# A change to a kernel

A Trainium2 kernel in raw Bass. Each change is traced through the code before it is run; then its result is given, and at the end why.

## The inputs

From the reference program:

~~~python
D_MODEL = 1024
BATCH = 1
SEQ = 1024
DEPTH = 1
DEC_BATCH = 8
DEC_SEQ = 1
PAST_LEN = 8192
PAGE_SIZE = 128
N_META = 16
MIX_WIDTH = D_MODEL
CONV_CH = MIX_WIDTH // 2
CONV_WIDTH = 3
RET_HEADS = 4
QK_DIM = (MIX_WIDTH // 2) // RET_HEADS
V_DIM = (MIX_WIDTH // 2) // RET_HEADS
RET_WIDTH = RET_HEADS * V_DIM
CHUNK = 128
D_FF = 4 * D_MODEL
ROPE_BASE = 10000.0
EPS = 1e-6
IN_WIDTHS = (CONV_CH, CONV_CH, CONV_CH, RET_HEADS * QK_DIM, RET_HEADS * QK_DIM, RET_WIDTH, RET_WIDTH)
IN_TOTAL = sum(IN_WIDTHS)
SPLITS = tuple(int(s) for s in np.cumsum(IN_WIDTHS)[:-1])
kernel_name = "hymba_conv_retention_decode_step"
_drawn_inputs = setup_inputs
def setup_inputs(seed: int = 0) -> dict:
    key = jax.random.key(seed)
    ks = jax.random.split(key, 16)
    f32 = jnp.float32
    return {
        "x_prompt": jax.random.normal(ks[0], (BATCH, SEQ, D_MODEL), f32),
        "x_sample": jax.random.normal(ks[1], (DEC_BATCH, DEC_SEQ, D_MODEL), f32),
        "cache_conv": jax.random.normal(ks[2], (DEPTH, DEC_BATCH, CONV_WIDTH - 1, CONV_CH), f32),
        "state_ret": 0.5 * jax.random.normal(ks[3], (DEPTH, DEC_BATCH, RET_HEADS, QK_DIM, V_DIM), f32),
        "meta_tokens": jax.random.normal(ks[4], (N_META, D_MODEL), f32),
        "norm_mix": 1.0 + 0.02 * jax.random.normal(ks[5], (DEPTH, D_MODEL), f32),
        "w_in": jax.random.normal(ks[6], (DEPTH, D_MODEL, IN_TOTAL), f32) * D_MODEL ** -0.5,
        "conv_w": jax.random.normal(ks[7], (DEPTH, CONV_WIDTH, CONV_CH), f32) * CONV_WIDTH ** -0.5,
        "w_out": jax.random.normal(ks[8], (DEPTH, MIX_WIDTH, D_MODEL), f32) * MIX_WIDTH ** -0.5,
        "norm_mlp": 1.0 + 0.02 * jax.random.normal(ks[9], (DEPTH, D_MODEL), f32),
        "w_up": jax.random.normal(ks[10], (DEPTH, D_MODEL, D_FF), f32) * D_MODEL ** -0.5,
        "w_down": jax.random.normal(ks[11], (DEPTH, D_FF, D_MODEL), f32) * D_FF ** -0.5,
        "norm_final": 1.0 + 0.02 * jax.random.normal(ks[12], (D_MODEL,), f32),
    }
def setup_inputs(seed=0):
    import zlib
    import numpy as np
    out = dict(_drawn_inputs(seed))
    spreads = {}
    factors = {'norm_mlp': 3.573, 'norm_final': 2.859}
    for name, (base, spread) in spreads.items():
        noise = np.random.default_rng([zlib.crc32(name.encode()), seed]).standard_normal(out[name].shape)
        drawn = base * np.exp(spread * noise) if base else spread * noise
        out[name] = __import__('jax').numpy.asarray(drawn.astype(out[name].dtype))
    for name, factor in factors.items():
        out[name] = (out[name] * factor).astype(out[name].dtype)
    return out
~~~

## The kernel

This version passes the check below. Parts that the changes do not touch are left out, as marked.

~~~python
from contextlib import ExitStack
import concourse.bass as bass
import numpy as np
from concourse import mybir
from concourse.alu_op_type import AluOpType as ALU
F32 = mybir.dt.float32
F32R = mybir.dt.float32r
ACT = mybir.ActivationFunctionType
P = 128
D = 1024
META = 16
SEQ = 1024
SAMPLES = 8
PAST = 8192
HEADS = 4
DFF = 4 * D
EPS = 1e-6
DK = 128
KT = D // P
PROMPT = META + SEQ
COLS = PROMPT + SAMPLES
# ... lines 22 to 27 stand in the diff
INUNITS = 6
CH = D // 2
SCALE = float(DK) ** -0.5
U0, C0, B0, Q0, K0, V0, G0 = (4 * i for i in range(7))
GMIX, GMLP, CW, CACHE = 0, KT, 2 * KT, 2 * KT + 12
PROWS = CACHE + SAMPLES * 2 * 4
GAM, GAMP, KDEC, KDECT = range(4)
G_IN = XT
G_HEAD = INUNITS * NT
G_OUT = G_IN + HEADS * G_HEAD
U_IN = KT
U_OUT = U_IN + HEADS * INUNITS
LOADS_OUT = [1 + 2 * HEADS] * 3 + [1]
HALF = (COLS - META) // 2
TQ = HALF // 2
# ... lines 43 to 46 left out
A_OP = ((0, 0), 1, (0, 1), 2, 0, (1, 1), 3)
BANK = (0, 1, 0, 1, 2, 1, 2)
# ... lines 49 to 65 left out
    c0 = META + HALF * half
# ... lines 67 to 97 left out
def program(nc, io):
    ctx = ExitStack()
    with ctx:
        place = [16512]
        def at(name, shape, dt, offset):
            return nc.alloc_sbuf_tensor_at(name, [P, *shape], dt, offset=offset)
        def region(size):
            here = place[0]
            place[0] = here + -(-size // 32) * 32
            assert place[0] <= 229344, place[0]
            return here
        def sem(name):
            return ctx.enter_context(nc.semaphore(name))
        W4 = 4 * COLS
# ... lines 112 to 122 left out
        k_rot = at("k_rot", [COLS], F32, o + XT * CH * 4)
# ... lines 124 to 129 left out
        OP = 4 * 4 * HALF
# ... lines 131 to 133 left out
        w2 = region(4 * 4096)
# ... lines 135 to 138 left out
        t = region(3 * W4 + XT * P * 4 + 2 * 4096)
        x_raw = at("x_raw", [3, D], F32, t)
        cu = at("cu", [COLS], F32, t)
        u_n = at("u_n", [COLS], F32, t + W4)
        o_tok = at("o_tok", [CHUNKS, P], F32, t + 2 * W4)
        q_dec = at("q_dec", [COLS], F32, t + 2 * W4 + XT * P * 4)
        state = at("state", [SAMPLES, P], F32, t + 3 * W4 + XT * P * 4)
        v_bc = at("v_bc", [SAMPLES, P], F32, t + 3 * W4 + XT * P * 4 + 4096)
        r1, r2 = region(8 * (START[0] + TW)), region(8 * (START[0] + TW))
        rot1 = at("rot1", [2, START[0] + TW], F32, r1)
# ... lines 149 to 158 stand in the diff
        hsc = at("hsc", [HEADS, 8], F32, region(128))
        ident_at = region(512)
        ident = at("ident", [P], F32, ident_at)
        ones = at("ones", [P], F32, region(512))
        prm = at("prm", [PROWS], F32, region(4 * PROWS))
        small = at("small", [104], F32, region(416))
        eps = small[:, 0:1]
        ssq_x, std_x, rstd_x = small[:, 1:10], small[:, 10:19], small[:, 19:28]
        ms_o, std_o, rstd_o = small[:, 28:38], small[:, 38:48], small[:, 48:58]
# ... lines 168 to 173 stand in the diff
        S_NEXT = S_LAST + 4 * 2 * HALF
        assert S_NEXT + 4 * HALF <= ident_at
        OP_HI = (z0, a + 2 * OP, a, y, z0 + 2 * OP, y + 2 * OP, o)
        OP_LO = (z0 + OP, a + 3 * OP, a + OP, y + OP, z0 + 3 * OP, y + 3 * OP, o + OP)
# ... lines 178 to 181 left out
        r_all = at("r_all", [2, HALF], F32, S_LAST)
        b_one = at("b_one", [HALF], F32, S_NEXT)
        up_raw = [at(f"up_raw{s}", [2, KT, P], F32, w + 8192 * (1 - s)) for s in range(2)]
        o2 = o + 2 * OP
# ... lines 186 to 190 left out
        std_row = [at("std_row0", [2, TQ], F32, o2 + 12288), at("std_row1", [2, TQ], F32, O_END)]
        std_col = at("std_col", [12], F32, S_NEXT + 2080)
        h_in = at("h_in", [4, HALF], F32, w)
        dn_raw = [at("dn_raw0", [4, 2, P], F32, w + OP), at("dn_raw1", [4, 2, P], F32, o2 + 12288)]
        dn_s = [at(f"dn_s{i}", [2, P], F32, w + OP + 4096 + 1024 * i if i < 3 else S_NEXT) for i in range(4)]
        assert OP + 4096 + 3072 <= 16384
        a1 = at("a1", [4, HALF], F32, o2)
        def mid_place(par, j, lo):
            at_q = 7 * par + j
            return (OP_LO if lo else OP_HI)[at_q // 2] + OP // 2 * (at_q % 2)
# ... lines 201 to 207 stand in the diff
                return SLOT[i // 2] + 2048 * (i % 2)
            if n == 1:
                return SECOND[i]
# ... lines 211 to 213 left out
        gain_f = at("gain_f", [D], F32, FREE[11])
        y_out = [at(f"y_out{s}", [D], F32, FREE[(12, 13, 9, 10)[s]]) for s in range(4)]
# ... lines 216 to 223 left out
            row, half = ACC[n][which]
            return hid[:, row, META + HALF * half:META + HALF * half + HALF]
        h_dram = nc.dram_tensor("h_dram", (P, KT, COLS - META), F32, kind="Internal").ap()
# ... lines 227 to 232 stand in the diff
        MAIN = bank[0:3]
        O_B, SC_B, KT_B, S_B, SMP_B = bank[3:8]
# ... lines 235 to 242 stand in the diff
        xT_done, xhi_done, xlo_done = sem("xT_done"), sem("xhi_done"), sem("xlo_done")
        ssqx_done, stdx_done, rstdx_done = sem("ssqx_done"), sem("stdx_done"), sem("rstdx_done")
        rx_moved, pack_ready = sem("rx_moved"), sem("pack_ready")
        rope_ready = sem("rope_ready")
        w_gained, w_high, w_ready = sem("w_gained"), sem("w_high"), sem("w_ready")
        main_done, main_read = sem("main_done"), sem("main_read")
# ... lines 249 to 254 stand in the diff
        smp_done, smp_read = sem("smp_done"), sem("smp_read")
        silu_done, vtail_ready = sem("silu_done"), sem("vtail_ready")
# ... lines 257 to 263 stand in the diff
        up_in, up_sums, up_high, up_ready = [sem("up_in0"), sem("up_in1")], sem("up_sums"), sem("up_high"), sem("up_ready")
        up_done, s1_done, x_copied, up_read = sem("up_done"), sem("s1_done"), sem("x_copied"), sem("up_read")
        up_scaled, mid_set, mid_sums = sem("up_scaled"), sem("mid_set"), sem("mid_sums")
        first_saved, rest_saved = [sem(f"first_saved{i}") for i in range(2)], [sem(f"rest_saved{i}") for i in range(2)]
        c22_saved, c21_saved = [sem(f"c22_saved{i}") for i in range(2)], [sem(f"c21_saved{i}") for i in range(2)]
        dn_in, dn_sums, dn_high, dn_ready = [sem("dn_in0"), sem("dn_in1")], sem("dn_sums"), sem("dn_high"), sem("dn_ready")
        dn_done, dn_read, a1_copied = sem("dn_done"), sem("dn_read"), sem("a1_copied")
        mid_in, mid_high, mid_ready = [sem(f"mid_in{j}") for j in range(7)], sem("mid_high"), sem("mid_ready")
        h_back, closed, gathered = [sem(f"h_back{i}") for i in range(4)], sem("closed"), sem("gathered")
        fT_done, fsq_done, fstd_done, frstd_done, f_ready = (sem(n) for n in (
            "fT_done", "fsq_done", "fstd_done", "frstd_done", "f_ready"))
        dve_own, passed = sem("dve_own"), sem("passed")
        def stores(passes, parity):
            return 16 * ((passes + 1 - parity) // 2)
        def wait_alone(engine, semaphore, value):
            engine.wait_ge(semaphore, value)
            engine.sem_inc(passed, 1)
        w_in_t = io["w_in"][0].rearrange("(k p) n -> p k n", p=P)
# ... lines 282 to 285 left out
        IN_TILES = [K0, Q0, U0, C0, G0, B0]
# ... lines 287 to 298 left out
        def unit(slot, ktiles):
            return w_raw[:, slot, :].rearrange("p (k n) -> p k n", k=ktiles)
        block = ctx.enter_context(nc.Block())
        @block.sync
        def _(sp):
            def load_x(i):
# ... lines 305 to 308 left out
                if i == 0:
                    sp.dma_start(x_raw[:, s, 0:CH], xp[0:P, 0:CH]).then_inc(x_half, 16)
                    sp.dma_start(ident[:, :], io["ident"]).then_inc(ident_in, 16)
                    sp.dma_start(unit(0, 2)[:, 0:1, :], w_in_t[:, 0:1, V0 * P:(V0 + 4) * P]).then_inc(wv_first, 16)
                    sp.dma_start(x_raw[:, s, CH:D], xp[0:P, CH:D]).then_inc(x_in[s], 16)
                    sp.dma_start(unit(0, 2)[:, 1:2, :], w_in_t[:, 1:2, V0 * P:(V0 + 4) * P]).then_inc(raw_in[0], 16)
# ... lines 315 to 320 left out
            def load_v(u):
                sp.dma_start(unit(u, 2), w_in_t[:, 2 * u:2 * u + 2, V0 * P:(V0 + 4) * P]).then_inc(raw_in[u], 16)
# ... lines 323 to 325 left out
            sp.dma_start(prm_raw[GMLP:GMLP + KT, :], io["norm_mlp"].rearrange("l (k p) -> (l k) p", p=P)).then_inc(prm_in, 16)
            sp.dma_start(prm_raw[CW:CW + 12, :], io["conv_w"].rearrange("l r (c p) -> (l r c) p", p=P)).then_inc(prm_in, 16)
            sp.dma_start(prm_raw[CACHE:PROWS, :], io["cache_conv"].rearrange("l b r (c p) -> (l b r c) p", p=P)).then_inc(prm_in, 16)
# ... lines 329 to 332 left out
            sp.dma_start(cosr[:, :], io["cos_t"]).then_inc(tab_in, 16)
            sp.dma_start(sinr[:, :], io["sin_t"]).then_inc(tab_in, 16)
            sp.dma_start(mask[:, :, :], io["mask_t"]).then_inc(tab_in, 16)
# ... lines 336 to 351 stand in the diff
            def load_up(u):
                for i in range(2):
                    c0 = P * (u + UNITS * i)
                    sp.dma_start(up_raw[u % 2][:, i, :, :], w_up_t[:, :, c0:c0 + P]).then_inc(up_in[u % 2], 16)
            def save_h(n):
                sp.wait_ge(h_done, 3 * n + 3)
                sp.dma_start(h_dram[:, n, :], hid[:, n, META:COLS]).then_inc(h_saved[n], 16)
# ... lines 359 to 370 left out
            for t in range(2):
                sp.wait_ge(std2_done, t + 1)
                sp.dma_start(s_dram.rearrange("(l t c) -> t l c", l=2, t=2)[t:t + 1, :, :], std_row[t][0:1, :, :]).then_inc(r_moved, 16)
            sp.wait_ge(r_moved, 32)
            sp.dma_start(std_col[0:86, :], s_dram.rearrange("(p c) -> p c", c=12)).then_inc(r_moved, 16)
# ... lines 376 to 382 stand in the diff
                sp.dma_start(m_dram[q, :, j, :], hid_half(j, 0)).then_inc((first_saved, c22_saved, c21_saved)[which][q % 2], 16)
            def store_sums(q):
                sp.wait_ge(mid_sums, 4 * q + 4)
# ... lines 386 to 449 left out
            for wi in range(NW):
# ... lines 451 to 458 left out
                        load_h(n + 1, i)
                if b > 1:
                    load_mids(wi)
# ... lines 462 to 468 stand in the diff
                if l is None:
                    for half in range(2):
                        r0 = HALF * half + c0
                        sp.dma_start(io["y_prompt"][0, r0:r0 + n, :], y[n * half:n * half + n, :]).then_inc(y_stored[i % 4], 16)
                elif l and c1 == HALF:
                    sp.dma_start(io["y_prompt"][0, HALF + c0:SEQ, :], y[0:n - SAMPLES, :]).then_inc(y_stored[i % 4], 16)
                    sp.dma_start(io["y_sample"].rearrange("b s d -> (b s) d"), y[n - SAMPLES:n, :]).then_inc(y_stored[i % 4], 16)
                elif i == len(FINAL) - 1:
                    r0 = HALF * l + c0
                    sp.dma_start(io["y_prompt"][0, r0:r0 + n, 0:CH], y[0:n, 0:CH]).then_inc(y_stored[i % 4], 16)
                else:
                    r0 = HALF * l + c0
                    sp.dma_start(io["y_prompt"][0, r0:r0 + n, :], y[0:n, :]).then_inc(y_stored[i % 4], 16)
# ... lines 482 to 484 left out
            sp.wait_ge(state_out, 16 * HEADS + 16)
            sp.wait_ge(S_out, 16 * HEADS + 16)
        @block.gpsimd
        def _(pool):
            g = nc.gpsimd
            def gain(slot, loaded, gtile, ktiles=KT, k0=0):
                pool.wait_ge(raw_in[slot], loaded)
# ... lines 492 to 497 left out
            pool.wait_ge(tab_in, 80)
# ... lines 499 to 587 left out
            def down_low(wi, i):
                n = dn_slot(wi)
                src = dn_raw[wi % 2][:, 2 * A_OP[i][0] + A_OP[i][1], :, :] if i in (0, 2, 5) else dn_s[A_OP[i]][:, :, :]
                pool.wait_ge(dn_high, 7 * wi + i + 1)
                g.tensor_tensor(dn_lo[n][i][:, :, :], src, dn_hi[n][i][:, :, :], ALU.subtract).then_inc(dn_ready, 1)
# ... lines 593 to 614 left out
        def _(act):
            s = nc.scalar
            def high(slot, dst_slot, used, dst=w_hi):
# ... lines 618 to 624 stand in the diff
                c0, c1 = tok(i)
                for hf in halves:
                    act.wait_ge(xT_done, 2 * i + hf + 1)
                    src = XT_B[i % 2][hf][:, :].rearrange("p (k c) -> p k c", c=P)[:, :, 0:rows_of(i)]
                    if i == XT - 1:
                        s.activation(x_end[:, 4 * hf:4 * hf + 4, 0:LAST], src, ACT.Copy)
                        s.activation(x_end[:, 4 * hf:4 * hf + 4, LAST:32], src[:, :, 0:32 - LAST], ACT.Copy)
                        for c0, c1, r0 in ENDS:
                            ins = s.activation(x_hi[:, 4 * hf:4 * hf + 4, c0:c1], src[:, :, r0:r0 + c1 - c0], ACT.Copy)
# ... lines 634 to 636 left out
            for i in range(XT):
                rows = rows_of(i)
                if i > 1:
                    x_high(i)
                if i == 0:
                    x_high(0, (0,))
                    act.wait_ge(prm_t, 1)
                    s.activation(prm[:, 0:KT], SMP_B[:, 0:KT], ACT.Copy).then_inc(prm_ready, 1)
                    act.wait_ge(prm_ready, 1)
                    for k in range(KT):
                        if k == 2:
                            x_high(0, (1,))
                        act.wait_ge(raw_in[k // 2] if k else wv_first, 16)
                        s.activation(wv_hi[:, k, :], unit(k // 2, 2)[:, k % 2, :], ACT.Copy, scale=prm[:, GMIX + k:GMIX + k + 1]).then_inc(w_high, 1)
                    act.wait_ge(prm_t, 2)
                    s.activation(prm[:, KT:PROWS], SMP_B[:, KT:PROWS], ACT.Copy).then_inc(prm_ready, 1)
# ... lines 653 to 656 left out
                s.activation(q_dec[0:rows, 0:D], x_raw[0:rows, i % 3, :], ACT.Square, accum_out=ssq_x[0:rows, i:i + 1]).then_inc(ssqx_done, 1)
# ... lines 658 to 660 left out
                s.activation(std_x[0:rows, i:i + 1], ssq_x[0:rows, i:i + 1], ACT.Sqrt, scale=1.0 / D, bias=eps[0:rows, :]).then_inc(stdx_done, 1)
            act.wait_ge(rstdx_done, XT)
            act.wait_ge(prm_t, 3)
            s.activation(r_rows[0:XT, :], SMP_B[0:XT, 0:P], ACT.Copy).then_inc(prm_ready, 1)
            act.wait_ge(prm_ready, 3)
            act.dma_start(rx_dram[META:PROMPT].rearrange("(c p) -> c p", p=P), r_rows[0:CHUNKS, :]).then_inc(rx_moved, 16)
            for c0, c1, r0 in ENDS:
                act.dma_start(rx_dram[c0:c1].unsqueeze(0), r_rows[CHUNKS:XT, r0:r0 + c1 - c0]).then_inc(rx_moved, 16)
# ... lines 669 to 671 left out
            act.dma_start(rstd_b[:, :], rx_dram[0:COLS].unsqueeze(0).to_broadcast([P, COLS])).then_inc(rx_moved, 16)
            act.wait_ge(main_read, G_IN)
            act.dma_start(io["v_smp"], v[META:LAST, XT - 1, :]).then_inc(vs_out, 16)
            def retention(h, step):
                if step > 0:
                    c = step - 1
                    act.wait_ge(o_done, CHUNKS * h + c + 1)
# ... lines 679 to 689 stand in the diff
                    ins = s.activation(y_hi[:, k0:k1, l, :], y_raw[:, k0:k1, c0:c1], ACT.Copy)
                ins.then_inc(yhi_done, 1)
            def head(h, last):
                for n in range(INUNITS):
                    if n + 1 < INUNITS or not last:
                        act.wait_ge(w_gained, INUNITS * h + n + 2)
                    else:
                        act.wait_ge(raw_in[0], 16 * (LOADS_OUT[0] + 1))
                    high((n + 1) % 3 if n + 1 < INUNITS else 0, (n + 1) % 2, G_HEAD * h + (G_IN + NT * n))
                    for t in range(NT):
                        j = NT * n + t
                        if chunk_step(2 * j) is not None:
                            retention(h, chunk_step(2 * j))
                        if j == 4:
                            act.wait_ge(rot_added, 6 * h + 3)
# ... lines 705 to 711 stand in the diff
                            retention(h, chunk_step(2 * j + 1))
                        if j == 11:
                            act.wait_ge(state_new, h + 1)
                            act.dma_start(io["new_ret_sample"][0, :, bass.ds(h, 1), :, :].rearrange("b h d e -> d (b h) e"), state[:, :, :]).then_inc(state_out, 16)
                        if j == 12:
                            act.wait_ge(smp_done, 2 * h + 1)
                            s.activation(o_smp[:, :], SMP_B[:, 0:SAMPLES], ACT.Copy)
                            s.activation(sq_smp[:, :], SMP_B[:, 0:SAMPLES], ACT.Square).then_inc(smp_read, 1)
                            s.activation(std_o[:, 0:CHUNKS], ms_o[:, 0:CHUNKS], ACT.Sqrt, scale=1.0 / DK, bias=eps).then_inc(std_ready, 1)
                            act.wait_ge(S_ready, 9 * h + 9)
                            act.dma_start(io["new_ret_prompt"][0, 0, bass.ds(h, 1), :, :].rearrange("h d e -> (h d) e"), S[:, :]).then_inc(S_out, 16)
                        if j == 13:
                            act.wait_ge(smp_done, 2 * h + 2)
                            s.activation(std_smp[:, :], SMP_B[:, SAMPLES:2 * SAMPLES], ACT.Sqrt, scale=1.0 / DK, bias=eps).then_inc(smp_read, 1)
# ... lines 726 to 730 left out
                if last:
                    most, rest = ((0, HEADS - 1), (HEADS, KT)), ((HEADS - 1, HEADS),)
                    act.wait_ge(y_ready, 2 * h + 4)
# ... lines 734 to 743 left out
            s.activation(c_rows[0:2 + SAMPLES, :], SMP_B[0:2 + SAMPLES, :], ACT.Copy).then_inc(crows_ready, 1)
# ... lines 745 to 759 left out
            def op_split(i, k):
# ... lines 761 to 767 left out
                src = hid_half(n, 1 if i in (1, 4, 6) else 0)
# ... lines 769 to 814 left out
            def down_split(wi, i):
# ... lines 816 to 826 left out
                if i in (0, 2, 5):
                    act.wait_ge(dn_in[wi % 2], 64 * (wi // 2 + 1))
                    src = dn_raw[wi % 2][:, 2 * A_OP[i][0] + A_OP[i][1], :, :]
                else:
                    act.wait_ge(dn_sums, 4 * wi + A_OP[i] + 1)
                    src = dn_s[A_OP[i]][:, :, :]
# ... lines 833 to 903 left out
            for i in range(len(FINAL)):
                rows, count = final_rows(i), final_count(i)
# ... lines 906 to 924 left out
        def _(dve):
# ... lines 926 to 933 left out
            def read_v(i):
                rows = rows_of(i)
                dve.wait_ge(rstdx_done, i + 1)
                dve.wait_ge(main_done, i + 1)
                src = MAIN[i % 3][0:rows, :]
                if i == XT - 1:
# ... lines 940 to 943 left out
                    src = vt[0:rows, :]
                d.tensor_scalar(v[0:rows, i, :], src, rstd_x[0:rows, i:i + 1], None, ALU.mult).then_inc(main_read, 1)
            def row_rms(i):
                rows = rows_of(i)
# ... lines 948 to 950 left out
            def x_low(i, halves=(0, 1)):
                c0, c1 = tok(i)
                for hf in halves:
                    dve.wait_ge(xhi_done, 2 * i + hf + 1)
                    src = XT_B[i % 2][hf][:, :].rearrange("p (k c) -> p k c", c=P)[:, :, 0:rows_of(i)]
# ... lines 956 to 962 left out
            for i in range(XT):
                if i > 1:
                    x_low(i)
                if i == 0:
                    x_low(0, (0,))
                    for k in range(KT):
# ... lines 969 to 971 left out
                        d.scalar_tensor_tensor(out=wv_lo[:, k, :], in0=unit(k // 2, 2)[:, k % 2, :], scalar=prm[:, GMIX + k:GMIX + k + 1],
                                               in1=wv_hi[:, k, :], op0=ALU.mult, op1=ALU.subtract).then_inc(w_ready, 1)
# ... lines 974 to 984 left out
            def retention(h, step):
                if step == 0:
                    dve.wait_ge(Sinc_done, 9 * h + 1)
                    dve.wait_ge(S_out, 16 * h + 16)
                    d.tensor_copy(S[:, :], S_B[:, 0:P]).then_inc(S_ready, 1)
                elif step > 0:
                    dve.wait_ge(Sinc_done, 9 * h + step + 1)
                    dve.wait_ge(S_ready, 9 * h + step)
# ... lines 993 to 999 stand in the diff
                dve.wait_ge(yhi_done, count)
                for k0, k1 in parts:
                    d.tensor_tensor(y_lo[:, k0:k1, c0:c1], y_raw[:, k0:k1, c0:c1], y_hi[:, k0:k1, l, :], ALU.subtract).then_inc(ylo_done, 1)
            def head(h, last):
# ... lines 1004 to 1009 left out
                for n in range(INUNITS):
                    for t in range(NT):
# ... lines 1012 to 1019 left out
                        if j == 13:
                            dve.wait_ge(std_ready, h + 1)
                            mine(d.reciprocal(rstd_o[:, 0:CHUNKS], std_o[:, 0:CHUNKS]))
                            d.tensor_tensor(o_tok[:, :, :], o_tok[:, :, :], rstd_o[:, 0:CHUNKS].unsqueeze(2).to_broadcast([P, CHUNKS, P]), ALU.mult).then_inc(o_normed, 1)
                        if j == 15:
# ... lines 1025 to 1030 left out
                            for i, yb in enumerate((SC_B, KT_B)):
                                dve.wait_ge(yT_done, 2 * h + i + 1)
                                yr = y_raw[:, bass.ds(4 + h, 1), META + CH * i:META + CH * i + CH]
                                d.tensor_tensor(yr, yb.unsqueeze(1), yr, ALU.mult).then_inc(y_ready, 1)
# ... lines 1035 to 1038 left out
                        if n < 2:
                            sl = j % 2
                            if j >= 2:
                                dve.wait_ge(rot_added, 6 * h + (j - 1))
# ... lines 1043 to 1048 stand in the diff
                            dve.wait_ge(u_ready, 3 * h + t + 1)
                            d.tensor_tensor(cu[:, a0:a1], pb[:, 0:w], u_n[:, a0:a1], ALU.mult).then_inc(main_read, 1)
                        elif n == 4:
                            d.tensor_tensor(y_raw[:, bass.ds(4 + h, 1), a0:a1], pb[:, 0:TW].unsqueeze(1), rstd_b[:, a0:a1].unsqueeze(1), ALU.mult).then_inc(main_read, 1)
                        else:
                            if t == 0:
                                dve.wait_ge(gate_ready, h + 1)
                            yb = y_raw[:, bass.ds(h, 1), a0:a1]
                            d.tensor_tensor(yb, pb[:, 0:TW].unsqueeze(1), yb, ALU.mult).then_inc(main_read, 1)
                        if chunk_step(2 * j + 1) is not None:
                            retention(h, chunk_step(2 * j + 1))
# ... lines 1060 to 1066 stand in the diff
                            if j == 10:
                                last_b.then_inc(state_new, 1)
                        if j == 11:
                            def cw(r):
                                return prm[:, bass.ds(h + (CW + 4 * r), 1)]
                            def cache(r):
                                rows_ = prm[:, CACHE:PROWS].rearrange("p (b r c) -> p r c b", b=SAMPLES, r=2)
                                return rows_[:, r, bass.ds(h, 1), :]
# ... lines 1075 to 1083 left out
                            d.tensor_copy(c_tail[:, bass.ds(h, 1), :], cucols(PROMPT - 2, COLS)).then_inc(ctail_done, 1)
                            d.scalar_tensor_tensor(out=yp, in0=cucols(META, PROMPT), scalar=cw(2), in1=yp, op0=ALU.mult, op1=ALU.add)
                            d.scalar_tensor_tensor(out=ys, in0=cucols(PROMPT, COLS), scalar=cw(2), in1=ys, op0=ALU.mult, op1=ALU.add).then_inc(conv_done, 1)
# ... lines 1087 to 1129 left out
            def op_rest(i, k):
                n = k + 4 if i in (2, 6) else k
                dve.wait_ge(op_high[i], k + 1)
                src = hid_half(n, 1 if i in (1, 4, 6) else 0)
# ... lines 1134 to 1143 left out
            def up_low(u, i):
                dve.wait_ge(up_high, 7 * u + i + 1)
                if i in (0, 2, 5):
                    r, c = A_OP[i]
                    src = up_raw[u % 2][:, r, 4 * c:4 * c + 4, :]
                else:
                    src = (up_s if u else up_s0)[A_OP[i]][:, :].rearrange("p (k n) -> p k n", n=P)
# ... lines 1151 to 1188 left out
            r_cols = halves(r_all[:, :, :].rearrange("p l c -> p (l c)")[:, 0:HALF]), halves(r_all[:, :, :].rearrange("p l c -> p (l c)")[:, HALF:2 * HALF])
            def scaled(q, which):
                x = (b11, b22, b21, b12)[which]
                src = pair[0][:, :, 0:TQ] if q and which == 0 else x
                if which:
                    dve.wait_ge(up_read, 5 * q + which + 2)
# ... lines 1195 to 1201 stand in the diff
                c12 = hid_half(3, 1)
                if i == 0:
                    dve.wait_ge(mid_set, 4 * q + 4)
# ... lines 1205 to 1207 left out
                elif i == 1:
# ... lines 1209 to 1218 left out
            for q in range(UNITS):
                yb, zb = pair[1][:, :, 0:TQ], pair[2][:, :, 0:TQ]
                for i in range(7):
# ... lines 1222 to 1273 left out
                    if q == 0 and i == 3:
                        for k in range(4):
                            op_rest(6, k)
                        dve.wait_ge(r_moved, 48)
                        d.reciprocal(std_col[0:86, :], std_col[0:86, :]).then_inc(rstd2_done, 1)
# ... lines 1279 to 1288 left out
            def final_norm(i, part=None):
                rows, j = final_rows(i), i % 2
                if part in (None, 0, 2):
                    dve.wait_ge(fstd_done, i + 1)
# ... lines 1293 to 1299 stand in the diff
                    d.scalar_tensor_tensor(out=y_out[i % 4][0:rows, :].rearrange("p (h c) -> p h c", h=2), in0=final_bank(i)[0:rows, :, :],
                                           scalar=rstd_f[0:rows, j:j + 1], in1=gain_f[0:rows, :].rearrange("p (h c) -> p h c", h=2),
                                           op0=ALU.mult, op1=ALU.mult).then_inc(f_ready, 1)
                elif part < 2:
                    f0, f1 = CH * part, CH * part + CH
                    ins = d.scalar_tensor_tensor(out=y_out[i % 4][0:rows, f0:f1], in0=final_bank(i)[0:rows, part, :], scalar=rstd_f[0:rows, j:j + 1],
                                                 in1=gain_f[0:rows, f0:f1], op0=ALU.mult, op1=ALU.mult)
                    if part or i == len(FINAL) - 1:
                        ins.then_inc(f_ready, 1)
            def first_sums():
                dve.wait_ge(fsq_done, FIRST_LATE + 1)
                d.tensor_scalar(eps_p, ssq_p, 1.0 / D, EPS, ALU.mult, ALU.add).then_inc(frstd_done, 1)
            for q, (b, n, ts) in enumerate(DN):
# ... lines 1313 to 1315 left out
                for i in range(7):
                    src = half_bank(i)[:, 0:c1 - c0].unsqueeze(1) if len(ts) == 1 else pair[BANK[i]][:, :, 0:TQ]
# ... lines 1318 to 1366 left out
        def _(pe):
            m_ = nc.tensor
# ... lines 1369 to 1378 left out
            def transposes(i, ks=range(KT)):
                rows = rows_of(i)
# ... lines 1381 to 1392 left out
            def v_rows(i):
# ... lines 1394 to 1407 left out
                if i == 0:
                    for k in range(KT):
                        if k == 1:
                            transposes(0, range(4, KT))
                        if k == KT - 2:
                            pe.wait_ge(prm_in, 48)
                            m_.transpose(SMP_B[:, 0:PROWS], prm_raw[0:PROWS, :], ident[0:PROWS, 0:PROWS]).then_inc(prm_t, 1)
# ... lines 1415 to 1419 left out
                        if k:
                            pe.wait_ge(w_ready, k)
                            m_.matmul(out, x_hi[:, k - 1, c0:c1], wv_lo[:, k - 1, :], start=False, stop=False)
                    pe.wait_ge(w_ready, KT)
                else:
                    for k in range(KT):
                        m_.matmul(out, x_hi[:, k, c0:c1], wv_hi[:, k, :], start=k == 0, stop=False)
                        m_.matmul(out, x_lo[:, k, c0:c1], wv_hi[:, k, :], start=False, stop=False)
                        if k < KT - 1:
                            m_.matmul(out, x_hi[:, k, c0:c1], wv_lo[:, k, :], start=False, stop=False)
                m_.matmul(out, x_hi[:, KT - 1, c0:c1], wv_lo[:, KT - 1, :], start=False, stop=True).then_inc(main_done, 1)
            def keep_warm(n):
                for _ in range(n):
                    m_.matmul(MAIN[2][:, 0:P], ones[:, :], ones[:, :], start=True, stop=True)
            pe.wait_ge(const_set, 2)
# ... lines 1435 to 1441 stand in the diff
                v_rows(i)
                if i + 2 < XT:
                    transposes(i + 2)
                if i == XT - 2:
                    pe.wait_ge(rstdx_done, XT)
                    m_.transpose(SMP_B[0:XT, 0:P], rstd_x, ident[:, :]).then_inc(prm_t, 1)
            def w_pairs(slot, src_hi, src_lo, a0, a1, order=range(KT), width=P, n0=0, hi=w_hi, lo=w_lo):
                return [(hi[:, slot, width * k + n0:width * k + n0 + P], lo[:, slot, width * k + n0:width * k + n0 + P],
# ... lines 1450 to 1458 stand in the diff
                    vc = v[:, c, bass.ds(h * P, P)]
                    pe.wait_ge(masked, CHUNKS * h + c + 1)
                    pe.wait_ge(S_ready, 9 * h + c + 1)
                    if c:
# ... lines 1463 to 1480 stand in the diff
                    for t in range(NT):
                        j = NT * n + t
                        a0, a1 = unit_cols(n, t)
# ... lines 1484 to 1491 left out
                        if j == 12:
                            pe.wait_ge(state_new, h + 1)
                            pe.wait_ge(rot_added, 6 * h + 6)
# ... lines 1495 to 1497 left out
                        if j == 13:
                            pe.wait_ge(smp_read, 2 * h + 1)
                            m_.matmul(SMP_B[:, SAMPLES:2 * SAMPLES], ones[:, :], sq_smp[:, :], start=True, stop=True).then_inc(smp_done, 1)
# ... lines 1501 to 1509 left out
            pe.wait_ge(ctail_done, HEADS)
            pe.wait_ge(smp_read, 2 * HEADS)
# ... lines 1512 to 1584 left out
            def final_transposes(i, fs=range(KT), early=False):
# ... lines 1586 to 1600 left out
                for f in fs:
                    src = rest_f[:, f, :] if l is None else acc(f % 4, 2 * (f // 4) + l)[:, c0:c1]
# ... lines 1603 to 1672 left out
def kernel(**inputs):
# ... lines 1674 to 1676 left out
    arrays, io = {}, {}
# ... lines 1678 to 1681 left out
    for name, a in arrays.items():
        io[name[:-5]] = nc.dram_tensor(name, a.shape, mybir.dt.from_np(a.dtype), kind="ExternalInput").ap()
    for name, shape in _OUTS.items():
        io[name] = nc.dram_tensor(name + "_dram", shape, F32, kind="ExternalOutput").ap()
    io["v_smp"] = nc.dram_tensor("v_smp_dram", (SAMPLES, CH), F32, kind="Internal").ap()
# ... lines 1687 to 1689 left out
~~~

## The check

Each version is built for the chip and then run in the instruction-level simulator with its race detector on. The run must end, and the outputs must be finite and agree with the reference within bounds. A version can fail by a data race, a semaphore race, a deadlock, NaN or inf, wrong values, a read of memory that it has not written, or a refusal by the build. The simulator fills memory that was never written with NaN and refuses most reads of bytes that still belong to an earlier tile.

## Change 1, to the kernel above

~~~diff
--- before.py
+++ after.py
@@ -22,6 +22,7 @@
 XT = -(-COLS // P)
 LAST = COLS - (XT - 1) * P
 CHUNKS = XT - 1
+SQ = 32
 NT = 3
 TW = (COLS - META) // NT
 START = [META + TW * t for t in range(NT)]
@@ -149,10 +150,9 @@
         rot2 = at("rot2", [2, START[0] + TW], F32, r2)
         prm_raw = at("prm_raw", [P], F32, r2)
         c_rows = at("c_rows", [CH], F32, r1)
-        k_tok = at("k_tok", [2, P], F32, w + 3 * 4096)
-        s_msk = at("s_msk", [2, P], F32, w + 3 * 4096 + 1024)
-        v_tail = at("v_tail", [P], F32, w + 3 * 4096 + 2048)
-        o_smp, sq_smp, std_smp, r_smp = (at(n, [SAMPLES], F32, w + 3 * 4096 + 2560 + 32 * i) for i, n in enumerate(("o_smp", "sq_smp", "std_smp", "r_smp")))
+        k_tok = at("k_tok", [CHUNKS, P], F32, w + 3 * 4096)
+        kA_sq = at("kA_sq", [SQ + CH], F32, t + 2 * W4)
+        kB_sq = at("kB_sq", [CH], F32, t + 2 * W4 + 4 * (SQ + CH))
         S = at("S", [P], F32, region(512))
         mask = at("mask", [HEADS, P], F32, region(2048))
         dec = at("dec", [HEADS, P], F32, region(2048))
@@ -168,6 +168,12 @@
         k_smp = small[:, 58:66]
         ssq_f, std_f, rstd_f = small[:, 96:98], small[:, 100:102], small[:, 102:104]
         c_tail = at("c_tail", [HEADS, 2 + SAMPLES], F32, region(160))
+        spare = region(2048)
+        s_msk = at("s_msk", [2, P], F32, spare)
+        v_tail = at("v_tail", [P], F32, spare + 1024)
+        k_meta = at("k_meta", [P], F32, spare + 1536)
+        smp = region(128)
+        o_smp, sq_smp, std_smp, r_smp = (at(n, [SAMPLES], F32, smp + 32 * i) for i, n in enumerate(("o_smp", "sq_smp", "std_smp", "r_smp")))
         z0 = rstd_at
         O_END = o + 4 * OP
         S_LAST = z0 + 4 * OP
@@ -201,7 +207,7 @@
         m_hi = [[at(f"m_hi{p}_{j}", [2, HALF], F32R, mid_place(p, j, 0)) for j in range(7)] for p in range(2)]
         m_lo = [[at(f"m_lo{p}_{j}", [2, HALF], F32R, mid_place(p, j, 1)) for j in range(7)] for p in range(2)]
         m_raw = [[at(f"m_raw{p}_{j}", [2, HALF], F32, mid_place(p, j, 1)) for j in range(7)] for p in range(2)]
-        SECOND = [w, w + 2048, w + 4096, w + 6144, w2 + 14336, o2 + OP, region(2048)]
+        SECOND = [w, w + 2048, w + 4096, w + 6144, w2 + 14336, o2 + OP, spare]
         FREE = [mid_place(0, j, lo) for j in range(7) for lo in range(2)]
         def dn_place(n, i):
             if n == 0:
@@ -227,6 +233,8 @@
         s_dram = nc.dram_tensor("s_dram", (COLS - META,), F32, kind="Internal").ap()
         rx_dram = nc.dram_tensor("rx_dram", (COLS,), F32, kind="Internal").ap()
         r_dram = nc.dram_tensor("r_dram", (COLS - META,), F32, kind="Internal").ap()
+        kA_dram = nc.dram_tensor("kA_dram", (P, SQ + CH), F32, kind="Internal").ap()
+        kB_dram = nc.dram_tensor("kB_dram", (P, CH), F32, kind="Internal").ap()
         m_dram = nc.dram_tensor("m_dram", (UNITS, P, 7, HALF), F32, kind="Internal").ap()
         pair = [ctx.enter_context(nc.psum_tensor(f"pair{i}", [P, 2, 512], F32)) for i in range(4)]
         bank = [pair[i // 2][:, i % 2, :] for i in range(8)]
@@ -235,8 +243,9 @@
         XT_B = [(bank[3], bank[4]), (bank[5], bank[6])]
         x_in, x_half, wv_first = [sem(f"x_in{i}") for i in range(3)], sem("x_half"), sem("wv_first")
         raw_in = [sem(f"raw_in{i}") for i in range(4)]
-        ident_in, mix_in, prm_in, tab_in = sem("ident_in"), sem("mix_in"), sem("prm_in"), sem("tab_in")
-        vs_out, state_in, vbc_in, gain_in = sem("vs_out"), sem("state_in"), sem("vbc_in"), sem("gain_in")
+        ident_in, norm_in, prm_in, tab_in = sem("ident_in"), sem("norm_in"), sem("prm_in"), sem("tab_in")
+        vs_out, state_in = sem("vs_out"), sem("state_in")
+        kA_moved, kB_moved = sem("kA_moved"), sem("kB_moved")
         state_out, S_out, conv_out = sem("state_out"), sem("S_out"), sem("conv_out")
         y_stored = [sem(f"y_stored{i}") for i in range(4)]
         const_set, prm_t, prm_ready = sem("const_set"), sem("prm_t"), sem("prm_ready")
@@ -249,6 +258,7 @@
         rot_added, q_ready, u_ready, gate_ready = sem("rot_added"), sem("q_ready"), sem("u_ready"), sem("gate_ready")
         conv_done = sem("conv_done")
         score_done, masked, ktok_ready = sem("score_done"), sem("masked"), sem("ktok_ready")
+        k_turned = sem("k_turned")
         o_done, o_read, Sinc_done, S_ready = sem("o_done"), sem("o_read"), sem("Sinc_done"), sem("S_ready")
         std_ready, o_normed, yT_done, y_ready = sem("std_ready"), sem("o_normed"), sem("yT_done"), sem("y_ready")
         ksmp_ready, state_dec, state_new = sem("ksmp_ready"), sem("state_dec"), sem("state_new")
@@ -257,7 +267,7 @@
         yhi_done, ylo_done = sem("yhi_done"), sem("ylo_done")
         ctail_done, ctailT_done, crows_ready = sem("ctail_done"), sem("ctailT_done"), sem("crows_ready")
         xs_done, h_done, hsq_done, ssq_done = sem("xs_done"), sem("h_done"), sem("hsq_done"), sem("ssq_done")
-        sum_done, std2_done, r_moved, rstd2_done, r_in = sem("sum_done"), sem("std2_done"), sem("r_moved"), sem("rstd2_done"), sem("r_in")
+        sum_done, std2_done, r_moved, rstd2_done = sem("sum_done"), sem("std2_done"), sem("r_moved"), sem("rstd2_done")
         one_done, t1_done, t2_done, t3_done, t4_done = sem("one_done"), sem("t1_done"), sem("t2_done"), sem("t3_done"), sem("t4_done")
         op_high, op_low = [sem(f"op_high{i}") for i in range(7)], [sem(f"op_low{i}") for i in range(7)]
         h_saved = [sem(f"h_saved{n}") for n in range(KT)]
@@ -336,16 +346,34 @@
             sp.dma_start(dec[:, :, :], io["dec_t"]).then_inc(tab_in, 16)
             sp.dma_start(hsc[:, :, :], io["hsc_t"]).then_inc(tab_in, 16)
             sp.dma_start(io["new_conv_sample"][0, :, 0, :], io["cache_conv"][0, :, 1, :]).then_inc(conv_out, 16)
-            with sp.Fori(0, HEADS) as h:
+            def turn_first(h):
+                sp.wait_ge(k_turned, 2 * h + 1)
+                sp.dma_start(kA_dram, kA_sq[:, :]).then_inc(kA_moved, 16)
+            def turn_rest(h):
+                sp.wait_ge(kA_moved, 96 * h + 16)
+                sp.dma_start(k_meta[0:META, :].rearrange("r (b s) -> r b s", s=SQ),
+                             kA_dram[:, 0:SQ].rearrange("(b r) s -> r b s", b=4)[0:META, :, :]).then_inc(kA_moved, 16)
+                for j in range(4):
+                    sp.dma_start(kA_sq[SQ * j:SQ * j + SQ, SQ:SQ + CH].rearrange("r (b x) -> r b x", b=4), kA_dram[:, SQ + P * j:SQ + P * j + P].rearrange("(b r) x -> r b x", b=4)).then_inc(kA_moved, 16)
+                sp.wait_ge(k_turned, 2 * h + 2)
+                sp.dma_start(kB_dram, kB_sq[:, :]).then_inc(kB_moved, 16)
+                sp.wait_ge(kB_moved, 80 * h + 16)
+                for j in range(4):
+                    sp.dma_start(kB_sq[SQ * j:SQ * j + SQ, :].rearrange("r (b x) -> r b x", b=4), kB_dram[:, P * j:P * j + P].rearrange("(b r) x -> r b x", b=4)).then_inc(kB_moved, 16)
+            for h in range(HEADS):
                 for n in range(INUNITS):
-                    wait_alone(sp, w_ready, INUNITS * h + (U_IN + n - 2))
-                    sp.dma_start(unit(n % 3, KT), w_in_t[:, :, bass.ds(h * P + IN_TILES[n] * P, P)]).then_inc(raw_in[n % 3], 16)
+                    sp.wait_ge(w_ready, INUNITS * h + (U_IN + n - 2))
+                    c0 = (h + IN_TILES[n]) * P
+                    sp.dma_start(unit(n % 3, KT), w_in_t[:, :, c0:c0 + P]).then_inc(raw_in[n % 3], 16)
                     if n == 3:
-                        wait_alone(sp, y_ready, 2 * h + 2)
-                        wait_alone(sp, state_out, 16 * h + 16)
+                        sp.wait_ge(y_ready, 2 * h + 2)
+                        sp.wait_ge(state_out, 16 * h + 16)
                         sp.wait_ge(vs_out, 16)
-                        sp.dma_start(state[:, :, :], io["state_ret"][0, :, bass.ds(h, 1), :, :].rearrange("b h d e -> d (b h) e")).then_inc(state_in, 16)
-                        sp.dma_start(v_bc[:, :, :], io["v_smp"][:, bass.ds(h * P, P)].unsqueeze(0).to_broadcast([P, SAMPLES, P])).then_inc(vbc_in, 16)
+                        sp.dma_start(state[:, :, :], io["state_ret"][0, :, h, :, :].rearrange("b d e -> d b e")).then_inc(state_in, 16)
+                        sp.dma_start(v_bc[:, :, :], io["v_smp"][:, h * P:h * P + P].unsqueeze(0).to_broadcast([P, SAMPLES, P])).then_inc(state_in, 16)
+                    if n == 4:
+                        turn_first(h)
+                turn_rest(h)
             def load_out(n):
                 sp.wait_ge(w_ready, U_OUT + n - 1)
                 sp.dma_start(unit(n % 2, KT), w_out_t[:, :, P * n:P * n + P]).then_inc(raw_in[n % 2], 16)
@@ -376,7 +404,7 @@
             sp.wait_ge(rstd2_done, 1)
             sp.dma_start(r_dram.rearrange("(p c) -> p c", c=12), std_col[0:86, :]).then_inc(r_moved, 16)
             sp.wait_ge(r_moved, 64)
-            sp.dma_start(r_all[:, :, :].rearrange("p l c -> p (l c)"), r_dram.unsqueeze(0).to_broadcast([P, COLS - META])).then_inc(r_in, 16)
+            sp.dma_start(r_all[:, :, :].rearrange("p l c -> p (l c)"), r_dram.unsqueeze(0).to_broadcast([P, COLS - META])).then_inc(r_moved, 16)
             def store_row(q, j):
                 which = (0, 6, 2).index(j)
                 sp.wait_ge(mid_set, 4 * q + which + 1)
@@ -462,7 +490,7 @@
                 if wi == 1:
                     store_sums(LASTU)
             sp.wait_ge(dn_done, 7 * (NW - 4))
-            sp.dma_start(gain_f[:, :], io["norm_final"].unsqueeze(0).to_broadcast([P, D])).then_inc(gain_in, 16)
+            sp.dma_start(gain_f[:, :], io["norm_final"].unsqueeze(0).to_broadcast([P, D])).then_inc(norm_in, 16)
             for i, (l, c0, c1) in enumerate(FINAL):
                 sp.wait_ge(f_ready, i + 1)
                 y, n = y_out[i % 4], c1 - c0
@@ -618,7 +646,7 @@
                 if used is not None:
                     act.wait_ge(main_done, used)
                 s.activation(dst[:, dst_slot, :], w_raw[:, slot, :], ACT.Copy).then_inc(w_high, 1)
-            act.dma_start(prm_raw[GMIX:GMIX + KT, :], io["norm_mix"].rearrange("l (k p) -> (l k) p", p=P)).then_inc(mix_in, 16)
+            act.dma_start(prm_raw[GMIX:GMIX + KT, :], io["norm_mix"].rearrange("l (k p) -> (l k) p", p=P)).then_inc(norm_in, 16)
             act.sem_inc(state_out, 16)
             act.sem_inc(S_out, 16)
             def x_high(i, halves=(0, 1)):
@@ -679,11 +707,16 @@
                     s.activation(o_tok[:, c, :], O_B[:, 0:P], ACT.Copy)
                     s.activation(O_B[:, P:2 * P], O_B[:, 0:P], ACT.Square, accum_out=ms_o[:, c:c + 1]).then_inc(o_read, 1)
                     act.wait_ge(o_read, CHUNKS * h + c + 1)
-                if step < CHUNKS:
-                    rows, kd = (META, KDECT) if step < 0 else (P, KDEC)
-                    wait_alone(act, score_done, 9 * h + step + 2)
-                    s.activation(k_tok[0:rows, step % 2, :], KT_B[0:rows, 0:P], ACT.Copy,
-                                 scale=hsc[0:rows, bass.ds(h, 1), kd:kd + 1].rearrange("p a b -> p (a b)")).then_inc(ktok_ready, 1)
+                if step in (-1, 2):
+                    c0, src = (0, kA_sq[:, SQ:SQ + CH]) if step < 0 else (4, kB_sq[:, :])
+                    if step < 0:
+                        wait_alone(act, kA_moved, 96 * h + 96)
+                        s.activation(k_meta[0:META, :], k_meta[0:META, :], ACT.Copy,
+                                     scale=hsc[0:META, bass.ds(h, 1), KDECT:KDECT + 1].rearrange("p a b -> p (a b)"))
+                    else:
+                        wait_alone(act, kB_moved, 80 * h + 80)
+                    s.activation(k_tok[:, c0:c0 + 4, :].rearrange("p c (b s) -> p b c s", s=SQ), src.rearrange("p (b c s) -> p b c s", b=4, s=SQ), ACT.Copy,
+                                 scale=hsc[:, bass.ds(h, 1), KDEC:KDEC + 1].rearrange("p a b -> p (a b)")).then_inc(ktok_ready, 1)
             def y_high(parts, l):
                 c0, c1 = cols(l)
                 for k0, k1 in parts:
@@ -705,7 +738,7 @@
                             s.activation(k_smp, k_rot[:, PROMPT:COLS], ACT.Copy, scale=SCALE).then_inc(ksmp_ready, 1)
                             s.activation(v_tail[0:META, :].unsqueeze(1), v[0:META, XT - 1:XT, bass.ds(h * P, P)], ACT.Copy).then_inc(vtail_ready, 1)
                         if j == 5:
-                            wait_alone(act, state_in, 16 * h + 16)
+                            wait_alone(act, state_in, 32 * h + 32)
                             s.activation(state[:, :, :], state[:, :, :], ACT.Copy,
                                          scale=hsc[:, bass.ds(h, 1), GAM:GAM + 1].rearrange("p a b -> p (a b)")).then_inc(state_dec, 1)
                         if chunk_step(2 * j + 1) is not None:
@@ -993,7 +1026,7 @@
                     d.scalar_tensor_tensor(out=S[:, :], in0=S[:, :], scalar=hsc[:, bass.ds(h, 1), GAMP:GAMP + 1].rearrange("p a b -> p (a b)"),
                                            in1=S_B[:, 0:P], op0=ALU.mult, op1=ALU.add).then_inc(S_ready, 1)
                 if 0 <= step < CHUNKS:
-                    dve.wait_ge(score_done, 9 * h + step + 2)
+                    dve.wait_ge(score_done, CHUNKS * h + step + 1)
                     d.tensor_tensor(s_msk[:, step % 2, :].unsqueeze(1), SC_B[:, 0:P].unsqueeze(1), mask[:, bass.ds(h, 1), :], ALU.mult).then_inc(masked, 1)
             def y_low(parts, l, count):
                 c0, c1 = cols(l)
@@ -1043,6 +1076,13 @@
                             d.tensor_tensor(rot1[:, sl, 0:w], pb[:, 0:w], cosr[:, a0:a1], ALU.mult)
                             d.tensor_tensor(rot2[0:64, sl, 0:w], pb[64:128, 0:w], sinr[64:128, a0:a1], ALU.mult)
                             d.tensor_tensor(rot2[64:128, sl, 0:w], pb[0:64, 0:w], sinr[0:64, a0:a1], ALU.mult).then_inc(main_read, 1)
+                            if j == 3:
+                                d.transpose(kA_sq[:, 0:SQ], k_rot[:, 0:SQ])
+                                d.transpose(kA_sq[:, SQ:SQ + CH].rearrange("p (j c s) -> p c j s", j=4, s=SQ),
+                                            k_rot[:, META:META + CH].rearrange("p (c j s) -> p c j s", j=4, s=SQ)).then_inc(k_turned, 1)
+                            if j == 4:
+                                d.transpose(kB_sq[:, :].rearrange("p (j c s) -> p c j s", j=4, s=SQ),
+                                            k_rot[:, META + CH:PROMPT].rearrange("p (c j s) -> p c j s", j=4, s=SQ)).then_inc(k_turned, 1)
                         elif n == 2:
                             d.tensor_tensor(u_n[:, a0:a1], pb[:, 0:w], rstd_b[:, a0:a1], ALU.mult).then_inc(main_read, 1)
                         elif n == 3:
@@ -1060,7 +1100,7 @@
                         if 7 <= j < 11:
                             if j == 7:
                                 dve.wait_ge(state_dec, h + 1)
-                                dve.wait_ge(vbc_in, 16 * h + 16)
+                                dve.wait_ge(state_in, 32 * h + 32)
                                 dve.wait_ge(ksmp_ready, h + 1)
                             for b in (2 * j - 14, 2 * j - 13):
                                 last_b = d.scalar_tensor_tensor(out=state[:, b, :], in0=v_bc[:, b, :], scalar=k_smp[:, b:b + 1], in1=state[:, b, :], op0=ALU.mult, op1=ALU.add)
@@ -1195,7 +1235,7 @@
                 if q == 0:
                     if which == 0:
                         dve.wait_ge(x_copied, 1)
-                    dve.wait_ge(r_in, 16)
+                    dve.wait_ge(r_moved, 80)
                 d.scalar_tensor_tensor(out=x, in0=src, scalar=0.0, in1=r_cols[which % 2], op0=ALU.max, op1=ALU.mult).then_inc(up_scaled, 1)
             def mid_sum(q, i):
                 c11, t2, c21, t3, t1, t4, c22 = (hid_half(j, 0) for j in range(7))
@@ -1293,7 +1333,7 @@
                     d.reciprocal(rstd_f[0:rows, j:j + 1], std_f[0:rows, j:j + 1]).then_inc(frstd_done, 1)
                     dve.wait_ge(frstd_done, final_count(i))
                     if i == 0:
-                        dve.wait_ge(gain_in, 16)
+                        dve.wait_ge(norm_in, 32)
                     if i >= 4:
                         dve.wait_ge(y_stored[i % 4], 16 * Y_FREE[i])
                 if part in (None, 3):
@@ -1435,7 +1475,7 @@
             keep_warm(WARM[0])
             pe.wait_ge(ident_in, 16)
             transposes(0, range(4))
-            pe.wait_ge(mix_in, 16)
+            pe.wait_ge(norm_in, 16)
             m_.transpose(SMP_B[:, 0:KT], prm_raw[0:KT, :], ident[0:KT, 0:KT]).then_inc(prm_t, 1)
             keep_warm(WARM[1])
             for i in range(XT):
@@ -1450,9 +1490,9 @@
                          src_hi[:, k, a0:a1], src_lo[:, k, a0:a1]) for k in order]
             def retention(h, step):
                 if step == 0:
-                    pe.wait_ge(ktok_ready, 9 * h + 1)
+                    pe.wait_ge(ktok_ready, 2 * h + 1)
                     wait_alone(pe, vtail_ready, h + 1)
-                    m_.matmul(S_B[:, 0:P], k_tok[0:META, 1, :], v_tail[0:META, :], start=True, stop=True).then_inc(Sinc_done, 1)
+                    m_.matmul(S_B[:, 0:P], k_meta[0:META, :], v_tail[0:META, :], start=True, stop=True).then_inc(Sinc_done, 1)
                 elif step > 0:
                     c = step - 1
                     c0 = META + P * c
@@ -1463,18 +1503,15 @@
                         pe.wait_ge(o_read, CHUNKS * h + c)
                     m_.matmul(O_B[:, 0:P], s_msk[:, c % 2, :], vc, start=True, stop=False)
                     m_.matmul(O_B[:, 0:P], q_dec[:, c0:c0 + P], S[:, :], start=False, stop=True).then_inc(o_done, 1)
-                    pe.wait_ge(ktok_ready, 9 * h + c + 2)
-                    m_.matmul(S_B[:, 0:P], k_tok[:, c % 2, :], vc, start=True, stop=True).then_inc(Sinc_done, 1)
-                if step < 0:
-                    pe.wait_ge(y_ready, 2 * h + 2)
-                    pe.wait_ge(rot_added, 6 * h + 3)
-                    m_.transpose(KT_B[0:META, 0:P], k_rot[:, 0:META], ident[:, :]).then_inc(score_done, 1)
-                elif step < CHUNKS:
+                    if c == 4:
+                        wait_alone(pe, ktok_ready, 2 * h + 2)
+                    m_.matmul(S_B[:, 0:P], k_tok[:, c, :], vc, start=True, stop=True).then_inc(Sinc_done, 1)
+                if 0 <= step < CHUNKS:
                     c0 = META + P * step
                     if step == 0:
                         pe.wait_ge(q_ready, h + 1)
-                    m_.matmul(SC_B[:, 0:P], k_rot[:, c0:c0 + P], q_dec[:, c0:c0 + P], start=True, stop=True)
-                    m_.transpose(KT_B[:, 0:P], k_rot[:, c0:c0 + P], ident[:, :]).then_inc(score_done, 1)
+                        pe.wait_ge(y_ready, 2 * h + 2)
+                    m_.matmul(SC_B[:, 0:P], k_rot[:, c0:c0 + P], q_dec[:, c0:c0 + P], start=True, stop=True).then_inc(score_done, 1)
             def head(h, last):
                 for n in range(INUNITS):
                     pe.wait_ge(w_ready, INUNITS * h + (U_IN + n + 1))
~~~

### Trace

1. The hunks in order.
- `SQ = 32`.
- `k_tok` grows to [8, 128] at w+12288. New `kA_sq`, `kB_sq` at t+2*W4.
- `s_msk`, `v_tail`, `k_meta` go to `spare`; the four sample columns go to `smp`.
- `SECOND[6]` becomes `spare`.
- `kA_dram`, `kB_dram` are added.
- `mix_in`+`gain_in` become `norm_in`; `vbc_in` folds into `state_in`, `r_in` into `r_moved`. `kA_moved`, `kB_moved`, `k_turned` are new.
- The SP head loop is unrolled, with `turn_first`/`turn_rest`.
- The `r_all`, `gain_f` and `norm_mix` loads use the merged semaphores.
- ACT scales keys at steps -1 and 2; its state wait becomes 32h+32.
- DVE: `score_done` becomes 8 per head, transposes at j==3 and j==4, merged waits.
- PE: the `KT_B` transposes go, `ktok_ready` becomes 2 per head, the y_ready wait moves to step 0.

2. Sizes. COLS=1048, XT=9, CHUNKS=8, W4=4192, CH=512, TW=344. `kA_sq` is 4*544=2176 bytes and `kB_sq` 2048, ending at 4224 of the 4608 bytes before `q_dec`. They lie over `o_tok` (4096 bytes) and, early on, `x_raw` slot 2, but not over `q_dec`. `k_tok` is 4096 bytes, exactly the fourth raw slot. `spare` holds 1024+512+512=2048. The total grows by `smp`, 128 bytes; the full sum cannot be formed because regions are left out. `ident_at` precedes the additions, so that assert is unchanged.

3. Do the block transposes yield chunk-major keys? A VectorE transpose acts on 32x32 blocks (the Trainium skill, VectorE, three transpose paths), SBUF to SBUF. For `kA_sq` the output view is `(j c s)` and the input `(c j s)`: kA[32b+r, 32+128j+32c+s] = k_rot[32b+s, 16+128c+32j+r]. Load j puts DRAM row 32b+r, column x=32c+s, at partition 32j+r, column 128b+x. ACT reads `(b c s)` and writes `c (b s)`, so k_tok[32j+r, c, 32b+s] = k_rot[32b+s, 16+128c+32j+r]. That is token p of chunk c, feature 32b+s. Correct. For c0=4 the source starts at META+CH=528 and ends at 1040; also correct. `k_meta[r, 32b+s]` = kA[32b+r, s] = k_rot[32b+s, r] for r<16. Correct.

4. Legality. The transposes read and write SBUF over 128 partitions with multiples of 32 and three free dims; the Trainium skill does not say how the builder treats three free dims. The DMAs have partitions in dim 0 on the SBUF side ([32, 4, 128] and [16, 4, 32]), so the later dims stay inside a row. ACT operands have three free dims.

5. Is `k_rot` complete when DVE transposes it? The wait is `rot_added, 6 * h + (j - 1)`. At j==3 that is 6h+2: two K tiles, reaching column 704 with a first tile of 360; 528 columns are read. At j==4 it is 6h+3: all K. Closed by that wait.

6. Counts. `kA_moved` per head: 16 (store) + 16 (meta) + 4*16 = 96. Head 0: SP waits 16, ACT 96; head 1: 112 and 192; head 3: 304 and 384. `kB_moved`: 16+64=80; waits 16/80, 96/160, 256/320. Both reading waits ask for the full sum. Can a later DMA fill an earlier wait? The next store needs `k_turned` 2h+3, which DVE gives after ACT has passed its waits (ACT, `ktok_ready`, PE, `Sinc_done`, DVE). No. `k_turned`: 2 per head; SP waits 2h+1, 2h+2.

7. Merged semaphores. `state_in`: two DMAs per head, both readers wait 32h+32. `norm_in`: PE waits 16 when only `norm_mix` can have been issued, since `norm_final` follows `wait_ge(dn_done, ...)`, which PE work raises; DVE waits 32. `r_moved`: 32, 48, 64, then 80 for `r_all`; each further DMA sits behind a wait on the count before it. Semaphores: four names removed, four added.

8. Overwrites of `kA_sq`/`kB_sq`. ACT writes `o_tok[:, c]` at step c+1. Bytes 0-2175 (chunks 0 to 4) alias `kA_sq`, which ACT read at step -1 after all its DMAs landed. `kB_sq` begins at 2176, inside chunk 4, written at step 5; ACT reads it at step 2, after writing only chunks 0 and 1 (bytes 0-1023). ACT's own `act.wait_ge(o_read, CHUNKS * h + c + 1)` at steps 3 and 4 counts an activation issued behind that read, so the step-5 write is ordered after it.
Next head: could DVE at j==3 overwrite `o_tok` while PE still transposes it? DVE at j==15 waits `yT_done, 2 * h + i + 1` for both banks, covering all eight chunks. Closed there. In head 0, `x_raw` slot 2 is free: DVE has waited `main_done` for every V tile, and its row norm follows ACT's square.

9. DRAM scratch and DMA order. `turn_rest` waits `kA_moved, 96 * h + 16` before reading `kA_dram` and writing into `kA_sq`, so the store has finished reading. The five loads touch disjoint bytes. `kB` has the same form.

10. `k_tok` and `k_meta`. Head h+1 writes after `k_turned`, which follows DVE's wait on head h's last `Sinc_done`, so PE has read them. V weights in slot 3 were read by ACT itself and by DVE before j==3. Inside step -1 the in-place `k_meta` scale carries no increment; the `k_tok` activation behind it does, on the same FIFO engine, and their bytes are separate. PE waits `ktok_ready` 2h+1 before step 0, and 2h+2 at c==4 before chunk 4. Chunks 0 to 3 are covered by the first.

11. What did the removed PE waits protect? `y_ready` 2h+2 guarded SC_B and KT_B after the y transposes; it now stands before the first score, and KT_B is no longer written in steps. S_B is written at step 0 ahead of that wait, but `ktok_ready` traces back to DVE's j==3, after DVE's last S_B read of the previous head and, for head 0, after x_low's reads; ACT's x_high is earlier on ACT. The removed `rot_added` 6h+3 guarded `k_rot`: scores wait `q_ready`, and ACT waits 6h+3 at j==4. The placement of step -1 and the producer of `q_ready` are left out; Q's rotation comes after K's, so the order follows if Pool or a `rot_added` waiter raises it.

12. `score_done`: eight increments per head, DVE waits 8h+step+1: 1..8, then 9..16, last 32. Step -1 has no body on PE and DVE. `s_msk` reuse: score step is issued behind the matmul that read the same slot, and matmuls complete in program order.

13. Can it hang? SP at n==4 waits `k_turned` 2h+1. DVE j==3 needs unit 1's weights, loaded earlier, and K tiles. The n==5 load needs w_ready 6h+11 (unit 2); ACT splits unit 2 at the start of n=1, before j=3. `turn_rest` needs DVE j==4. ACT at step -1 needs those DMAs; the old step -1 depended on K's third tile, which suggests j of 3 or more, after that split. No printed line makes DVE j==3 or j==4 depend on ACT's step -1. At step 2 ACT's only new wait is on kB, whose chain ends at DVE j==4, before Q finishes. No cycle is seen.

14. Weighing. Values, counts, aliasing and order close. The riskiest access is the `o_tok` alias, closed by ACT's `o_done` and `o_read` waits and DVE's `yT_done` wait. What stays open is the hidden `chunk_step` and `q_ready` lines, the transpose's operand shape, and 128 bytes of space. The forecast is a pass.

Verdict before the run: it passes the check (chance of passing: 77 in 100).

### Result

The version passed the check. It also gave the right result on a Trainium2 chip.

## Why change 1 passed

A near version failed with a data race:

~~~text
RaceCondition: Single-core race (core 0)
READ(dn_lo1_6_232) without proper synchronization with prior op WRITE(dn_s3_147) which is Pool instruction #217, but this READ is only synchronized with Pool instructions through #213.
Prior Instruction I-1954 :  PL TensorTensor wait:S[dn_sums]>=26 out=[dt.float32@dn_s3_147_set:[[256, 128], [1, 256]]] in=[dt.float32@dn_raw0_142_set+256:[[1024, 128], [1, 256]], dt.float32@dn_s1_145_set:[[256, 128], [1, 256]]] op=AluOpType.subtract  update:S[dn_sums]++1
[cut]
~~~

From that version to this one:

~~~diff
--- before.py
+++ after.py
@@ -152,10 +152,4 @@
         c_rows = at("c_rows", [CH], F32, r1)
         k_tok = at("k_tok", [CHUNKS, P], F32, w + 3 * 4096)
-        spare = region(2048)
-        s_msk = at("s_msk", [2, P], F32, spare)
-        v_tail = at("v_tail", [P], F32, spare + 1024)
-        k_meta = at("k_meta", [P], F32, spare + 1536)
-        smp = region(128)
-        o_smp, sq_smp, std_smp, r_smp = (at(n, [SAMPLES], F32, smp + 32 * i) for i, n in enumerate(("o_smp", "sq_smp", "std_smp", "r_smp")))
         kA_sq = at("kA_sq", [SQ + CH], F32, t + 2 * W4)
         kB_sq = at("kB_sq", [CH], F32, t + 2 * W4 + 4 * (SQ + CH))
@@ -175,4 +169,10 @@
         ssq_f, std_f, rstd_f = small[:, 96:98], small[:, 100:102], small[:, 102:104]
         c_tail = at("c_tail", [HEADS, 2 + SAMPLES], F32, region(160))
+        spare = region(2048)
+        s_msk = at("s_msk", [2, P], F32, spare)
+        v_tail = at("v_tail", [P], F32, spare + 1024)
+        k_meta = at("k_meta", [P], F32, spare + 1536)
+        smp = region(128)
+        o_smp, sq_smp, std_smp, r_smp = (at(n, [SAMPLES], F32, smp + 32 * i) for i, n in enumerate(("o_smp", "sq_smp", "std_smp", "r_smp")))
         z0 = rstd_at
         O_END = o + 4 * OP
~~~

The place most easily broken is the second life of the new scratch. `SECOND = [..., spare]` puts down-projection weights of slot 1 in the same 2048 bytes, while other late tensors are overlaid from `z0`: `dn_s` puts its fourth tensor at `S_NEXT`. The rule comes from the code: the overlay's printed guard, `assert S_NEXT + 4 * HALF <= ident_at`, bounds it from above only.

In the passing version `spare = region(2048)` stands after `c_tail`, hence above `ident_at`, and `dn_s3`, 1024 bytes at `S_NEXT`, lies below it.

The near version allocated `spare` and `smp` before `S`, `mask`, `dec` and `hsc`, so `spare` began 2048+128+512+2048+2048+128 = 6912 bytes below `ident_at`. That places it below the limit, where the assert still holds but says nothing of `spare`. The message names exactly that pair: a read of `dn_lo1_6`, a slot-1 tensor with index 6, against Pool's write of `dn_s3`. `dn_place` for slot 1 returns `SECOND[i]`, so index 6 is `spare`. The exact address of `S_NEXT` rests on left-out lines; the overlap follows from the message. No semaphore orders the two, since they were meant to be separate bytes. The reader is likely a PE matmul; the message does not name its engine.

The trace in hindsight. The forecast was right. Step 2 decided it: "`ident_at` precedes the additions, so that assert is unchanged" is the true fact that keeps `spare` clear of `S_NEXT`. It was used only as a build check; the trace never asked which late tensors reach `SECOND[6]`, and step 14 named the `o_tok` alias as riskiest. That alias is closed: chunk 4 starts at byte 2048 and `kB_sq` at 2176, and ACT reads `kB_sq` at step 2 and waits `o_read` at steps 3 and 4, before its step-5 write.

Steps 11 and 13 leaned on the left-out `chunk_step` and `q_ready` lines. The result settles those, the three-dim transpose operands and the 128 bytes of space.

To carry over. When a change moves a hand-placed region that a later phase reuses under another name, check its new address against every overlay computed from a base offset; an assert on the overlay's upper end does not cover a region allocated below that end.
